# A change to a kernel

A Trainium2 kernel in raw Bass. Each change is traced through the code before it is run; then its result is given, and at the end why.

## The inputs

From the reference program:

~~~python
D_MODEL = 1024
BATCH = 1
SEQ = 1024
DEPTH = 2
N_EVEN = (DEPTH + 1) // 2
N_ODD = DEPTH // 2
HEAD_DIM = 64
EPS = 1e-6
A_WIDTH = D_MODEL // 2
A_EXPAND = 128
A_HEADS = A_WIDTH // A_EXPAND
A_HEAD_V = A_WIDTH // A_HEADS
A_CHUNK = 32
B_WIDTH = D_MODEL - A_WIDTH
B_HEADS = B_WIDTH // HEAD_DIM
DILATED_PATTERNS = ((128, 1), (512, 4), (2048, 16))
B_QBLOCK = 128
EVEN_IN = 4 * A_WIDTH + 3 * B_WIDTH
C_HEADS = D_MODEL // HEAD_DIM
C_KV_HEADS = 4
C_GROUP = C_HEADS // C_KV_HEADS
C_KV_WIDTH = C_KV_HEADS * HEAD_DIM
CMP_LEN = 32
CMP_STRIDE = 16
CMP_HIDDEN = 2 * HEAD_DIM
SLC_BLOCK = 64
SLC_TOPN = 8
SLC_QBLOCK = 32
WIN = 512
WIN_QBLOCK = 128
ODD_IN = D_MODEL + 6 * C_KV_WIDTH + 3 * C_HEADS
D_FF = -(-8 * D_MODEL // (3 * 256)) * 256
kernel_name = 'hybrid_hgrn2_dilated_nsa_trunk'
_drawn_inputs = setup_inputs
def setup_inputs(seed: int = 0) -> dict:
    key = jax.random.key(seed)
    ks = jax.random.split(key, 20)
    def nrm(k, shape, scale):
        return jax.random.normal(k, shape, jnp.float32) * scale
    def gain(k, shape):
        return 1.0 + 0.02 * jax.random.normal(k, shape, jnp.float32)
    return {
        'x': nrm(ks[0], (BATCH, SEQ, D_MODEL), 1.0),
        'attn_norm': gain(ks[1], (DEPTH, D_MODEL)),
        'ffn_norm': gain(ks[2], (DEPTH, D_MODEL)),
        'hy_w_in': nrm(ks[3], (N_EVEN, D_MODEL, EVEN_IN), D_MODEL ** -0.5),
        'hy_lb_logits': nrm(ks[4], (N_EVEN, A_WIDTH), 0.1),
        'hy_o_gain': gain(ks[5], (N_EVEN, A_WIDTH)),
        'hy_q_gain': gain(ks[6], (N_EVEN, HEAD_DIM)),
        'hy_k_gain': gain(ks[7], (N_EVEN, HEAD_DIM)),
        'hy_w_out': nrm(ks[8], (N_EVEN, D_MODEL, D_MODEL), D_MODEL ** -0.5),
        'nsa_w_in': nrm(ks[9], (N_ODD, D_MODEL, ODD_IN), D_MODEL ** -0.5),
        'nsa_q_gain': gain(ks[10], (N_ODD, HEAD_DIM)),
        'nsa_k_gain': gain(ks[11], (N_ODD, 3, HEAD_DIM)),
        'nsa_cmp_pe': nrm(ks[12], (N_ODD, 2, CMP_LEN, HEAD_DIM), 0.1),
        'nsa_cmp_w1': nrm(ks[13], (N_ODD, 2, CMP_LEN * HEAD_DIM, CMP_HIDDEN), (CMP_LEN * HEAD_DIM) ** -0.5),
        'nsa_cmp_w2': nrm(ks[14], (N_ODD, 2, CMP_HIDDEN, HEAD_DIM), CMP_HIDDEN ** -0.5),
        'nsa_w_out': nrm(ks[15], (N_ODD, D_MODEL, D_MODEL), D_MODEL ** -0.5),
        'ffn_w_gate': nrm(ks[16], (DEPTH, D_MODEL, D_FF), D_MODEL ** -0.5),
        'ffn_w_up': nrm(ks[17], (DEPTH, D_MODEL, D_FF), D_MODEL ** -0.5),
        'ffn_w_down': nrm(ks[18], (DEPTH, D_FF, D_MODEL), D_FF ** -0.5),
    }
def setup_inputs(seed=0):
    import zlib
    import numpy as np
    out = dict(_drawn_inputs(seed))
    spreads = {}
    factors = {'attn_norm': 3.107,
     'ffn_norm': 2.864,
     'hy_o_gain': 5.926,
     'hy_q_gain': 8.0,
     'hy_k_gain': 8.0,
     'nsa_q_gain': 8.0,
     'nsa_k_gain': 8.0}
    for name, (base, spread) in spreads.items():
        noise = np.random.default_rng([zlib.crc32(name.encode()), seed]).standard_normal(out[name].shape)
        drawn = base * np.exp(spread * noise) if base else spread * noise
        out[name] = __import__('jax').numpy.asarray(drawn.astype(out[name].dtype))
    for name, factor in factors.items():
        out[name] = (out[name] * factor).astype(out[name].dtype)
    return out
~~~

## The kernel

This version passes the check below. Parts that the changes do not touch are left out, as marked.

~~~python
import math
from contextlib import ExitStack
import concourse.bass as bass
import numpy as np
from concourse import mybir
F32 = mybir.dt.float32
F32R = mybir.dt.float32r
I32 = mybir.dt.int32
ALU = mybir.AluOpType
ACT = mybir.ActivationFunctionType
AX = mybir.AxisListType
P = 128
SEQ = 1024
DM = 1024
TT = SEQ // P
KD = DM // P
# ... lines 17 to 20 left out
BANK = 512
A_WIDTH = DM // 2
# ... lines 23 to 28 left out
KV_W = KV_HEADS * HD
# ... lines 30 to 38 left out
class Stage:
# ... lines 40 to 50 left out
    def sb(self, name, shape, dt=F32):
        return self.ctx.enter_context(self.nc.sbuf_tensor(f"{self.name}_{name}", shape, dt))
    def ps(self, name, shape, dt=F32):
        return self.ctx.enter_context(self.nc.psum_tensor(f"{self.name}_{name}", shape, dt))
    def sem(self, name):
        self.sems.append(self.nc.alloc_semaphore(f"{self.name}_{name}"))
# ... lines 57 to 61 left out
def mix_out_stage(nc, name, mixed, hT, w, x_sb, gain, ident, o_gain=None, o_gate=None, o_ss=None):
    a_hi, a_lo = hT
    M, H = "mixed", "next"
    order = [(M, 0), (M, 1), (M, 2), (M, 3), (H, 0), (H, 1), (M, 4), (H, 2), (M, 5), (H, 3), (M, 6), (H, 4), (M, 7), (H, 5),
             (H, 6), (H, 7)]
    nth = {job: n for n, job in enumerate(order)}
    pair = [(0, 0), (1, 0), (0, 1), (1, 1)]
    place = {tc: n for n, tc in enumerate(pair + [(t, c) for t in range(2, TT) for c in range(2)])}
    RW = 4
    with Stage(nc, name) as st:
# ... lines 72 to 117 left out
        def _(pe):
# ... lines 119 to 130 left out
            def products(t, c, k):
# ... lines 132 to 146 left out
            for k in range(KD):
                for t in range(2):
                    products(t, 0, k)
            transposes(M, 2)
            for k in range(KD):
                for t in range(2):
                    products(t, 1, k)
            for t in range(2, TT):
                if t + 1 < TT:
                    transposes(M, t + 1)
                for k in range(KD):
                    products(t, 0, k)
                if t == 2:
                    transposes(H, 0)
                for k in range(KD):
                    products(t, 1, k)
# ... lines 163 to 289 left out
def ffn_stage(nc, name, hT, w_gate, w_up, w_down, x_sb, out=None):
# ... lines 291 to 295 left out
    S = TT // 2
    R = 4
    PASSES = [(c, half) for c in range(DM // BANK) for half in range(2)]
    tiles, of_group = [], []
    for g, G in enumerate(GROUPS):
        of_group.append(range(len(tiles), len(tiles) + len(PASSES) * G))
        tiles += [(g, p, k) for p in range(len(PASSES)) for k in range(G)]
    with Stage(nc, name) as st:
# ... lines 304 to 313 left out
        acc_d = st.ps("acc_d", [P, S, BANK])
# ... lines 315 to 325 left out
        def last_of(f):
            for g, G in enumerate(GROUPS):
# ... lines 328 to 331 left out
        def _(sp):
# ... lines 333 to 358 left out
            if out is not None:
                ov = out.rearrange("o (t p) d -> p (o t) d", p=P)
                for p, (c, half) in enumerate(PASSES):
                    tiles_of, cols = slice(half * S, half * S + S), slice(c * BANK, (c + 1) * BANK)
                    sp.wait_ge(added, ((len(GROUPS) - 1) * len(PASSES) + p + 1) * S)
                    sp.dma_start(ov[:, tiles_of, cols], x_sb[:, tiles_of, cols]).then_inc(x_out, 16)
                sp.wait_ge(x_out, 16 * len(PASSES))
        @block.tensor
        def _(pe):
            def up(f):
                for m in range(2):
# ... lines 370 to 372 left out
                    for k in range(KD):
                        for w, h in ((w_hi, hT[0]), (w_hi, hT[1]), (w_lo, hT[0])):
                            for half in range(2):
                                end = k == KD - 1 and w is w_lo
                                ins = nc.tensor.matmul(acc[:, m, half, :].rearrange("p (t c) -> p t c", c=P), w[:, m, k, :],
                                                       h[:, half * S:(half + 1) * S, k, :],
# ... lines 379 to 381 left out
            def down(g):
                G = GROUPS[g]
                for n in of_group[g]:
                    _, p, k = tiles[n]
                    half = PASSES[p][1]
                    done = (g * len(PASSES) + p) * S
# ... lines 388 to 390 left out
                    for x in range(S):
                        t = half * S + x
                        if k == 0 and done:
                            pe.wait_ge(added, done + x + 1 - S)
                        rows = slice(t * P, (t + 1) * P)
# ... lines 396 to 408 left out
        def _(act):
# ... lines 410 to 414 left out
            def high_down(n):
                act.wait_ge(d_in[n % R], 16 * (n // R + 1))
                if n >= R:
                    g, p, k = tiles[n - R]
                    ended = g * len(PASSES) + p
                    if k == GROUPS[g] - 1:
                        act.wait_ge(down_done, (ended + 1) * S)
# ... lines 422 to 448 left out
        def _(dve):
# ... lines 450 to 457 left out
            def add(g, p):
                c, half = PASSES[p]
                for x in range(S):
                    dve.wait_ge(down_done, (g * len(PASSES) + p) * S + x + 1)
                    rows = x_sb[:, half * S + x, c * BANK:(c + 1) * BANK]
# ... lines 463 to 490 left out
def hgrn_stage(nc, proj, lb_logits, mixed, o_ss, ident):
# ... lines 492 to 500 left out
    with Stage(nc, "hg") as st:
# ... lines 502 to 510 left out
        qb2 = st.sb("qb", [P, 2, SEQ])
# ... lines 512 to 528 left out
        ps_o = st.ps("ps_o", [P, 1, BANK])
# ... lines 530 to 539 left out
        cols = lambda c0: proj[:, c0:c0 + A_WIDTH].rearrange("(t p) (i x v) -> p t i x v", p=P, x=2, v=V)
        q_cols, f_cols, v_cols = cols(0), cols(A_WIDTH), cols(2 * A_WIDTH)
# ... lines 542 to 552 left out
        def _(sp):
            with nc.allow_non_contiguous_dma(reason="a bound per partition"):
                sp.dma_start(lb0[:], lb_logits.rearrange("o (h k) -> k (o h)", k=P)).then_inc(lb_in, 16)
            def load_qf(it, x):
                for n, src in enumerate((f_cols, q_cols)):
# ... lines 558 to 570 left out
        def _(pool):
# ... lines 572 to 580 left out
            for n, h in enumerate(LEVELS):
# ... lines 582 to 585 left out
            for n, h in enumerate(LEVELS):
# ... lines 587 to 593 left out
            for n, h in enumerate(LEVELS):
# ... lines 595 to 616 left out
        def _(pe):
# ... lines 618 to 628 left out
            def scores(it, x, c):
# ... lines 630 to 637 left out
                for n in range(NB, NL):
                    g = lev2[:, x, n, c * P:(c + 1) * P]
                    nc.tensor.matmul(ps_n[:, 0, (1 + n - NB) * P:(2 + n - NB) * P], g, g, start=True, stop=True, skip_group_check=True)
                for s in range(D8):
                    pairs = near2[:, x, off[s]:off[s + 1]].rearrange("p (n c) -> p n c", c=width[s])[:, c * CB:(c + 1) * CB, :]
                    nc.tensor.matmul(ps_n[:, 0, 0:P].rearrange("p (n c) -> p n c", c=D8)[:, :, s:], pick[:, s, :], pairs,
                                     start=s == 0, stop=s == D8 - 1, skip_group_check=True)
# ... lines 645 to 647 left out
            def outputs(it, x, c):
# ... lines 649 to 653 left out
                for n in range(NL + 1):
                    ins = nc.tensor.matmul(ps_o[:, 0, 0:V], sm[:, c % 2, n, :], v[:, x, c, :], start=n == 0,
                                           stop=c == 0 and n == NL)
                if c:
                    ins = nc.tensor.matmul(ps_o[:, 0, 0:V], qb2[:, x, c * P:(c + 1) * P], state[:, c % 2, :], start=False, stop=True)
# ... lines 659 to 672 left out
        def _(act):
# ... lines 674 to 698 left out
            def take(it, x, c):
# ... lines 700 to 704 left out
                nc.scalar.activation(o_sq[:], ps_o[:, 0, 0:V], ACT.Square, accum_out=sums).then_inc(squared, 1)
                nc.scalar.activation(dst[:, c, bass.ds(it, 1), x, :].rearrange("p o v -> p (o v)"),
                                     ps_o[:, 0, 0:V], ACT.Copy).then_inc(o_taken, 1)
# ... lines 708 to 717 left out
        def _(dve):
# ... lines 719 to 730 left out
            def prepare(it, x, part):
# ... lines 732 to 734 left out
                qb, kl, near = qb2[:, x, :], kl2[:, x, :], near2[:, x, :]
# ... lines 736 to 750 left out
                elif part == 2:
# ... lines 752 to 757 left out
                    for n, h in enumerate(LEVELS):
# ... lines 759 to 763 left out
                elif part == 3:
                    for s in range(D8):
                        behind, key = near_of(b[:], s)
                        ins = nc.vector.tensor_tensor(near_s(s), behind, key, ALU.subtract)
# ... lines 768 to 770 left out
                    nc.vector.tensor_tensor(qb, qb, q[:], ALU.mult).then_inc(g_done, 1)
# ... lines 772 to 813 left out
def project_stage(nc, name, x_sb, gain, w, chunks, ident, x=None, rows=None):
    LP, LC = 32, SEQ // 32
    KH = 2 * KV_HEADS
    ROWS_AT = (10, 18)
    NC = len(chunks)
    N = NC * TT
    RW, R, RT = 4, 2 * KD, 2
    hs = [n for n in range(N) if chunks[n // TT][3] is not None]
    ns = [n for n in range(N) if chunks[n // TT][2] is not None]
    normed = [n for n in hs if chunks[n // TT][3][2] is not None]
    split = [n for n in hs if chunks[n // TT][3][5] is not None]
    jobs = [c for c in range(NC) if chunks[c][3] is not None and chunks[c][3][2] is not None]
    stored, total = {}, [0] * RT
    for i, n in enumerate(hs):
        _, _, _, _, whole, parts = chunks[n // TT][3]
        total[i % RT] += 32 * ((whole is not None) + (2 if parts is not None else 0))
        stored[n] = total[i % RT]
    with Stage(nc, name) as st:
# ... lines 832 to 835 left out
        tok = st.sb("tok", [P, 2, BANK])
# ... lines 837 to 840 left out
        if rows is not None:
            pos_i = st.sb("pos_i", [LP, LC], I32)
            pos = st.sb("pos", [LP, LC])
# ... lines 844 to 870 left out
        def width(n):
            return chunks[n // TT][3][1] * HD
# ... lines 873 to 883 left out
        def _(sp):
            def load(m):
                c, k = divmod(m, KD)
                col, cols = chunks[c][:2]
# ... lines 888 to 890 left out
                sp.dma_start(raw[:, m % RW, 0:cols], w[k * P:(k + 1) * P, col:col + cols]).then_inc(w_in[m % RW], 16)
            def store(n):
                t = n % TT
                _, _, natural, heads = chunks[n // TT]
# ... lines 895 to 898 left out
                if heads is not None:
                    i = hs.index(n)
                    _, count, _, _, whole, parts = heads
                    if parts is not None:
# ... lines 903 to 905 left out
                    for src, dst in ([(wholeT, whole)] if whole is not None else []) + (
                            [(hi, parts[0]), (lo, parts[1])] if parts is not None else []):
# ... lines 908 to 935 left out
            with nc.allow_non_contiguous_dma(reason="a gain per partition"):
                for c in jobs:
                    for e in range(2):
                        sp.dma_start(gains[e * HD:(e + 1) * HD, c:c + 1], chunks[c][3][2].rearrange("(d o) -> d o", o=1))\
# ... lines 940 to 959 left out
        def _(pe):
            def matmuls(n):
                c, t = divmod(n, TT)
                cols = chunks[c][1]
# ... lines 964 to 970 left out
                for k in range(KD):
# ... lines 972 to 975 left out
                    r_hi, r_lo = (y[:, m % R, 0:cols] for y in (w_hi, w_lo))
                    nc.tensor.matmul(acc[:, n % 4, 0:cols], x_hi, r_hi, start=k == 0, stop=False)
                    nc.tensor.matmul(acc[:, n % 4, 0:cols], x_hi, r_lo, start=False, stop=False)
                    ins = nc.tensor.matmul(acc[:, n % 4, 0:cols], x_lo, r_hi, start=False, stop=k == KD - 1)
                ins.then_inc(acc_done, 1)
            def transposes(n):
# ... lines 982 to 985 left out
                for j in range(width(n) // P):
                    ins = nc.tensor.transpose(tr[:, i % 2, j * P:(j + 1) * P], tok[:, i % 2, j * P:(j + 1) * P], ident[:])
# ... lines 988 to 1007 left out
        def _(act):
            def high(m):
                cols = chunks[m // KD][1]
# ... lines 1011 to 1013 left out
                nc.scalar.activation(w_hi[:, m % R, 0:cols], raw[:, m % RW, 0:cols], ACT.Copy).then_inc(hi_done, 1)
            def take_acc(n):
                _, _, natural, heads = chunks[n // TT]
# ... lines 1017 to 1039 left out
            def square_root(n):
                i = normed.index(n)
                act.wait_ge(ms_done, i + 1)
                hn = chunks[n // TT][3][1]
# ... lines 1044 to 1090 left out
        def _(dve):
            def low(m):
                cols = chunks[m // KD][1]
                dve.wait_ge(hi_done, m + 1)
                nc.vector.tensor_tensor(w_lo[:, m % R, 0:cols], raw[:, m % RW, 0:cols], w_hi[:, m % R, 0:cols].bitcast(F32),
                                        ALU.subtract).then_inc(lo_done, 1)
            def sums(n):
                i = normed.index(n)
                hn = chunks[n // TT][3][1]
# ... lines 1100 to 1104 left out
            def tokens(n):
                off, hn = chunks[n // TT][3][:2]
# ... lines 1107 to 1119 left out
                if n in normed:
                    nc.vector.tensor_tensor(tok[:, i % 2, 0:hn * HD].rearrange("p (h d) -> p h d", d=HD),
# ... lines 1122 to 1124 left out
                else:
                    nc.vector.tensor_copy(tok[:, i % 2, 0:hn * HD], src).then_inc(tok_done, 1)
# ... lines 1127 to 1145 left out
            def make_rows(n):
                slopes = rows[0][n][0]
                of, hi_, lo_ = row_parts(n)
                if n == 0:
                    dve.wait_ge(pos_done, 1)
                    nc.vector.tensor_copy(pos[:], pos_i[:]).then_inc(pos_done, 1)
                    dve.wait_ge(pos_done, 2)
                    nc.vector.tensor_copy(k_rows[:, 0, :, :], pos[:].rearrange("p (o c) -> p o c", o=1).to_broadcast([LP, KH, LC]))\
# ... lines 1154 to 1158 left out
                for i, slope in enumerate(slopes):
                    nc.vector.memset(of[:, 0, i, :], slope)
                    ins = nc.vector.tensor_scalar(of[:, 1, i, :], pos[:], -slope, 1.0, ALU.mult, ALU.mult)
# ... lines 1162 to 1175 left out
            for c in range(NC):
                scale = chunks[c][3][3] if c in jobs else 1.0
# ... lines 1178 to 1189 left out
                    make_rows(ROWS_AT.index(n))
                if rows is not None and n - 1 in ROWS_AT:
                    rows_low(ROWS_AT.index(n - 1))
                if n - 1 in split:
                    part(n - 1)
                if n in hs:
                    tokens(n)
class Branch:
    def __init__(self, kT, v, group, rows, cols, at, span, gate0=0, selected=False):
        self.kT, self.v, self.group, self.rows, self.cols, self.at = kT, v, group, rows, [c for c in cols if c is not None], at
        self.span, self.gate0, self.selected = span, gate0, selected
    def runs(self, dists):
        out = []
        for pos, d in enumerate(dists):
            if d in self.at:
                if out and out[-1][0] + out[-1][1] == pos:
                    out[-1][1] += 1
                else:
                    out.append([pos, 1])
        return out
def attention_stage(nc, name, n_heads, qT, branches, mixed, col0, ident, gates=None, selT=None):
    NB = len(branches)
    S = 4
    W = S * P
    V1 = HD + 1
    SEL0 = HA + 2
    TOP = 96
    TC = 32
    SETS = 2
    per_head = branches[0].group == 1
    H = 2 if per_head else GROUP
    ROUNDS = n_heads // H
    units = [(hh if per_head else br, hh, br, strip) for br in range(NB) for hh in range(H) for strip in range(TT // S)]
    U = len(units)
    chunks, of_unit = [], []
# ... lines 1225 to 1232 stand in the diff
        n0 = len(pieces)
        for x in range(S):
            i = strip * S + x
            k0 = max(0, i + 1 - branches[br].span)
            pieces += [(u, x, j, min(S, i + 1 - j), h) for h, j in enumerate(range(k0, i + 1, S))]
        pieces_of.append(range(n0, len(pieces)))
    M = len(pieces)
    last_of_set = [max(c for c in range(C) if units[chunks[c][0]][0] == s) + 1 for s in range(SETS)]
    last_of_head = [max(c for c in range(C) if units[chunks[c][0]][1] == h) + 1 for h in range(H)]
    AHEAD, EARLY = (4, 2) if per_head else (5, 3)
    R = 6
    RB = 3
    n_qa, n_qb, n_ka, n_kb = 2 + (selT is not None), 2, 2, 2
    links = 1 if gates is None else 2
    with Stage(nc, name) as st:
        qa, qb = (st.sb(n, [P, H, SEQ], F32R) for n in ("qa", "qb"))
        ka, kb = (st.sb(n, [P, SETS, SEQ], F32R) for n in ("ka", "kb"))
        v_raw = st.sb("v_raw", [P, SETS, TT, HD])
        v_hi, v_lo = (st.sb(n, [P, SETS, TT, V1], F32R) for n in ("v_hi", "v_lo"))
        base = st.sb("base", [P, SEQ])
        ident_r = st.sb("ident_r", [P, P], F32R)
        top = st.sb("top", [P, U, TC])
        turned = st.sb("turned", [P, U, TC])
        pr = st.sb("pr", [P, R, W])
        p_hi, p_lo = (st.sb(n, [P, R, W], F32R) for n in ("p_hi", "p_lo"))
        oT = st.sb("oT", [V1, 2, W])
        spent = st.sb("spent", [P, 2, W])
        rl = st.sb("rl", [P, U, S])
        sc = st.sb("sc", [P, U, S])
        o_sb = st.sb("o", [P, S, HD])
        dilated = gates is None
        more = st.sb("more", [P, 3, SEQ]) if dilated else None
        ps_m = st.ps("ps_m", [P, 2, BANK])
        ps_s = st.ps("ps_s", [P, RB, BANK])
        ps_o = st.ps("ps_o", [V1, 2, BANK])
        ps_t = st.ps("ps_t", [P, 1, BANK])
        qa_in, qb_in = ([st.sem(f"{x}_in{h}") for h in range(H)] for x in ("qa", "qb"))
        ka_in, kb_in = ([st.sem(f"{x}_in{s}") for s in range(SETS)] for x in ("ka", "kb"))
# ... lines 1271 to 1281 left out
        bias_tr_of = [ps_s[:, 0:2, :].rearrange("p a b -> p (a b)"), ps_m[:].rearrange("p a b -> p (a b)")]
        NBIAS = 1 if dilated else 2
        reach = ((128, 1), (512, 4), (2048, 16))
        maxima_at = {step: [] for step in range(-C, C)}
        for u in range(U):
            before = of_unit[u - 1]
            room = before[:len(before) - len(before) // 4]
            for x, m in enumerate(pieces_of[u]):
                early = room[x * len(room) // len(pieces_of[u])] - AHEAD - EARLY
                if u == 0 or (per_head and units[u][3] == 0):
                    early = of_unit[u][0] - AHEAD - EARLY - S + x * (S - 1) // S
                maxima_at[early].append(m)
        ends = {of_unit[u][-1]: u for u in range(U)}
        row_events = {}
        for u in range(U):
            row_events.setdefault(max(at for at in maxima_at if pieces_of[u][-1] in maxima_at[at]), []).append(u)
        split_at = {min(of_unit[u][0] for u in range(U) if units[u][0] == s) - 3: s for s in range(SETS)}
        first_of_set = {min(of_unit[u][0] for u in range(U) if units[u][0] == s): s for s in range(SETS)}
        def kv_of(it, s):
            b = branches[0 if per_head else s]
            vv = b.v.rearrange("(t p) (g d) -> p t g d", p=P, d=HD)
            if per_head:
                keys = [part.rearrange("(i s) r t -> i s r t", s=2)[bass.ds(it, 1), s, :, :] for part in b.kT]
                vs = vv.rearrange("p t (i s) d -> p t i s d", s=2)[:, :, bass.ds(it, 1), s, :]
            else:
                g = it
                keys = [part[bass.ds(g, 1), :, :] for part in b.kT]
                vs = vv[:, :, bass.ds(g, 1), :]
            return [x.rearrange("o r t -> (o r) t") for x in keys], vs.rearrange("p t o d -> p t (o d)")
        def events(at, it, c, last):
            return [(it, x) for x in at.get(c, [])] + ([] if last else [(it + 1, x) for x in at.get(c - C, [])])
        def ahead(it, c, last):
            return [(it, c)] if c < C else [] if last else [(it + 1, c - C)]
        def ended(it, c, first):
            if c >= 0:
                return [(it, ends[c])] if c in ends else []
            return [(it - 1, ends[c + C])] if not first and c + C in ends else []
# ... lines 1319 to 1327 left out
        def _(sp):
# ... lines 1329 to 1331 left out
            def load_qa(it, s):
                qv = q_of(it, s)
                for to, of in ((qa[0:HA, s, :], qv[0]), (qa[HA:HA + 2, s, :], qv[1][HD:HA, :])):
                    sp.dma_start(to.bitcast(F32), of).then_inc(qa_in[s], 16)
                if selT is not None:
                    blocks = selT[bass.ds(it, 1), :, :].rearrange("o r t -> (o r) t")
                    sp.dma_start(qa[SEL0:SEL0 + N_SLC, s, :].bitcast(F32), blocks).then_inc(qa_in[s], 16)
            def load_qb(it, s):
                qv = q_of(it, s)
                for to, of in ((qb[0:HD, s, :], qv[1][0:HD, :]), (qb[HD:P, s, :], qv[0][0:HD, :])):
                    sp.dma_start(to.bitcast(F32), of).then_inc(qb_in[s], 16)
            def load_ka(it, s):
                hi = kv_of(it, s)[0][0]
                for to, of in ((ka[0:HA, s, :], hi), (ka[HA:HA + 2, s, :], hi[HD:HA, :])):
                    sp.dma_start(to.bitcast(F32), of).then_inc(ka_in[s], 16)
            def load_kb(it, s):
                hi, lo = kv_of(it, s)[0]
                for to, of in ((kb[0:HD, s, :], hi), (kb[HD:P, s, :], lo)):
# ... lines 1350 to 1364 left out
            def load_row(it, back, u):
                _, hh, br, strip = units[u]
                sp.wait_ge(turned_done, it * U + (u + 1 - back * U))
                if br:
                    sp.nop(nofuse=True)
                    earlier = units.index((0, hh, 0, strip))
                    sp.wait_ge(s_done, it * C + (of_unit[earlier][-1] + 1 - back * C))
                to = qa[TOP:TOP + 1, hh, strip * W:(strip + 1) * W].rearrange("o (x c) -> o x c", c=P)
                for b in range(0, P, TC):
                    sp.dma_start(to[:, :, b:b + TC].bitcast(F32), turned[b:b + S, u, :]).then_inc(row_in[u], 16)
# ... lines 1375 to 1378 left out
            reload += [(min(last_of_set[s], C - 1), pv_done, last_of_set[s], load_v, s) for s in range(SETS)]
            for c in range(-C, 0):
                for u in row_events.get(c, []):
                    load_row(0, 0, u)
            with sp.Fori(1, ROUNDS) as it:
                for c in range(C):
                    for u in row_events.get(c, []):
                        load_row(it, 1, u)
                    for u in row_events.get(c - C, []):
                        load_row(it, 0, u)
                    for at, sem, done, load, s in reload:
                        if at == c:
                            sp.wait_ge(sem, it * C + done - C)
                            load(it, s)
            for c in range(C):
# ... lines 1394 to 1402 left out
                                    pattern=[[1, SEQ]], channel_multiplier=-SLC).then_inc(block_row, 1)
            pool.wait_ge(block_row, 2)
            nc.gpsimd.affine_select(out=base[:], in_=base[:], compare_op=ALU.is_ge, fill=0.0, base=SLC - 1 - SLC * SEL0,
                                    pattern=[[-1, SEQ]], channel_multiplier=SLC).then_inc(block_row, 1)
            if dilated:
                pool.wait_ge(bias_step, 15)
                nc.gpsimd.affine_select(out=temp(0), in_=more[:, 0, :], compare_op=ALU.is_ge, fill=NEG, base=SEQ - P,
                                        pattern=[[-1, SEQ]], channel_multiplier=1).then_inc(bias_done, 1)
            else:
                nc.gpsimd.memset(temp(0), 0.0).then_inc(bias_step, 1)
                pool.wait_ge(bias_step, 1)
                nc.gpsimd.affine_select(out=temp(0), in_=temp(0), compare_op=ALU.is_ge, fill=NEG, base=SEQ - P,
                                        pattern=[[-1, SEQ]], channel_multiplier=1).then_inc(bias_done, 1)
                pool.wait_ge(bias_done, 1)
                nc.gpsimd.affine_select(out=temp(1), in_=temp(0), compare_op=ALU.is_ge, fill=NEG, base=WIN - 1 - (SEQ - P),
                                        pattern=[[1, SEQ]], channel_multiplier=-1).then_inc(bias_done, 1)
        @block.tensor
        def _(pe):
            for n in range(NBIAS):
                pe.wait_ge(bias_done, n + 1)
                for d in range(TT):
                    at = SEQ - (d + 1) * P
                    ins = nc.tensor.transpose(bias_tr_of[n][:, d * P:(d + 1) * P], temp(n)[:, at:at + P], ident[:])
                ins.then_inc(bias_tr, 1)
            pe.wait_ge(setup, 7)
            pe.wait_ge(cols_done, NBIAS)
            def maxima(it, m):
                u, x, j, w, _ = pieces[m]
                s, hh, br, strip = units[u]
                i = strip * S + x
                if m == pieces_of[u][0] and strip == 0:
                    pe.wait_ge(qa_in[hh], (it + 1) * (16 * n_qa))
                    pe.wait_ge(ka_in[s], (it + 1) * (16 * n_ka))
                if not cold(it, m, 2):
                    pe.wait_ge(piece_done, it * M + m - 1)
# ... lines 1438 to 1446 stand in the diff
                        pe.wait_ge(qb_in[hh], (it + 1) * (16 * n_qb))
# ... lines 1448 to 1476 stand in the diff
                pe.wait_ge(o_free, it * U + u + 1)
                for n in range(S):
                    ins = nc.tensor.transpose(ps_t[:, 0, n * V1:(n + 1) * V1], oT[:, u % 2, n * P:(n + 1) * P],
                                              ident[0:V1, 0:V1])
                ins.then_inc(t_done, 1)
            for c in range(-C, 0):
                for m in maxima_at[c]:
                    maxima(0, m)
                if c + AHEAD >= 0:
                    scores(0, c + AHEAD)
            def body(it, first, last):
                for c in range(C):
                    todo = events(maxima_at, it, c, last)
                    half = (len(todo) + 1) // 2
                    for i, m in todo[:half]:
                        maxima(i, m)
                    for i, n in ahead(it, c + AHEAD, last):
                        scores(i, n)
                    for i, m in todo[half:]:
                        maxima(i, m)
                    values(it, c)
                    for i, u in ended(it, c - 2, first):
                        back(i, u)
                if last:
                    back(it, U - 1)
            rounds(pe, body)
        @block.scalar
        def _(act):
            nc.scalar.activation(ident_r[:], ident[:], ACT.Copy).then_inc(setup, 1)
            act.wait_ge(block_row, 3)
            for s in range(SETS):
                zero = 1.0 if branches[0 if per_head else s].selected else 0.0
                nc.scalar.activation(ka[HD:P, s, :], base[HD:P, :], ACT.Copy, scale=zero).then_inc(setup, 1)
            act.wait_ge(setup, 5)
# ... lines 1511 to 1523 stand in the diff
                nc.scalar.activation(p_hi[:, c % R, 0:w], pr[:, c % R, 0:w], ACT.Copy).then_inc(hi_done, 1)
            def evacuate(it, u):
                act.wait_ge(pv_done, it * C + of_unit[u][-1] + 1)
                if not cold(it, u, 2):
                    act.wait_ge(t_done, it * U + u - 1)
                nc.scalar.activation(oT[:, u % 2, :], ps_o[:, u % 2, :], ACT.Copy).then_inc(oT_done, 1)
            def split(it, s):
                act.wait_ge(v_in[s], it * 16 + 16)
                nc.scalar.activation(v_hi[:, s, :, 0:HD], v_raw[:, s, :, :], ACT.Copy).then_inc(v_hi_done, 1)
            for n in range(NBIAS):
                act.wait_ge(bias_done, n + 1)
                nc.scalar.activation(branches[n].rows[:], temp(n), ACT.Copy)
                act.wait_ge(bias_tr, n + 1)
                nc.scalar.activation(branches[n].cols[0][:], bias_tr_of[n], ACT.Copy).then_inc(cols_hi if dilated else cols_done, 1)
            split(0, 0)
            for c in range(3):
                exps(0, c)
            high(0, 0)
            def body(it, first, last):
                for c in range(C):
                    for i, s in events(split_events, it, c, last):
                        split(i, s)
                    for i, n in ahead(it, c + 3, last):
                        exps(i, n)
                    for i, n in ahead(it, c + 1, last):
                        high(i, n)
                    for i, u in ended(it, c - 1, first):
                        evacuate(i, u)
                if last:
                    evacuate(it, U - 1)
            rounds(act, body)
        @block.vector
        def _(dve):
            nc.vector.memset(qa[HD:P, :, :].bitcast(F32), 0.0).then_inc(setup, 1)
            nc.vector.memset(top[:], 0.0).then_inc(setup, 1)
            for to, value in ((v_hi, 1.0), (v_lo, 0.0)):
                nc.vector.memset(to[:, :, :, HD:V1].bitcast(F32), value)
            nc.vector.memset(o_sb[:], 0.0).then_inc(o_free, 1)
            if dilated:
# ... lines 1563 to 1567 left out
                for n, (reached, dilation) in enumerate(reach[1:]):
# ... lines 1569 to 1573 left out
                    nc.vector.scalar_tensor_tensor(b, df, float(reached), a, ALU.is_le, ALU.mult).then_inc(bias_step, 1)
                    dve.wait_ge(bias_step, at + 3)
                    nc.vector.tensor_tensor(c, c, b, ALU.add).then_inc(bias_step, 1)
                    dve.wait_ge(bias_step, at + 4)
                nc.vector.tensor_scalar(a, c, 0.0, NEG, ALU.is_equal, ALU.mult).then_inc(bias_step, 1)
                for n, count in enumerate((2, 3)):
                    at = 11 + 2 * n
                    nc.vector.tensor_scalar(b, c, float(count), math.log(count), ALU.is_equal, ALU.mult).then_inc(bias_step, 1)
                    dve.wait_ge(bias_step, at + 1)
                    nc.vector.tensor_tensor(a, a, b, ALU.add).then_inc(bias_step, 1)
                    dve.wait_ge(bias_step, at + 2)
                dve.wait_ge(cols_hi, 1)
                nc.vector.tensor_tensor(branches[0].cols[1][:], bias_tr_of[0], branches[0].cols[0][:].bitcast(F32), ALU.subtract)\
                    .then_inc(cols_done, 1)
            def maximum(it, m):
                u, x, j, w, half = pieces[m]
                at = half * S + x
                _, _, br, strip = units[u]
                far = strip * S + x - j
                masked = branches[br].runs([far - y for y in range(w)])
                if masked and not cold(it, m, 2):
                    dve.wait_ge(piece_done, it * M + m - 1)
                dve.wait_ge(m_done, it * M + m + 1)
                if masked:
                    dve.nop(nofuse=True)
                    rows = branches[br].rows[:, SEQ - (far + 1) * P:SEQ - (far + 1 - w) * P]
                    nc.vector.tensor_tensor_reduce(spent[:, m % 2, 0:w * P], ps_m[:, m % 2, 0:w * P], rows.bitcast(F32), 1.0, 2 * NEG,
                                                   ALU.add, ALU.max, top[:, u, at:at + 1]).then_inc(piece_done, 1)
                else:
                    nc.vector.tensor_reduce(top[:, u, at:at + 1], ps_m[:, m % 2, 0:w * P], AX.X, ALU.max).then_inc(piece_done, 1)
                if m == pieces_of[u][-1]:
                    dve.wait_ge(piece_done, it * M + m + 1)
                    nc.vector.tensor_tensor(top[:, u, 0:S], top[:, u, 0:S], top[:, u, half * S:half * S + S], ALU.max)\
                        .then_inc(top_done, 1)
                    dve.wait_ge(top_done, it * U + u + 1)
                    if not cold(it, 0, 1):
# ... lines 1610 to 1616 stand in the diff
            def output(it, u):
                _, hh, br, strip = units[u]
                done = (it * U + u) * links
                tiles = mixed[:, strip * S:(strip + 1) * S, col0:col0 + n_heads * HD]
                dst = tiles.rearrange("p t (i s d) -> p t i s d", s=H, d=HD)[:, :, bass.ds(it, 1), hh, :]
                dst = dst.rearrange("p t o d -> p t (o d)")
                bank = ps_t[:, 0, 0:S * V1].rearrange("p (t d) -> p t d", d=V1)
                dve.wait_ge(t_done, it * U + u + 1)
                nc.vector.reciprocal(rl[:, u, :], bank[:, :, HD]).then_inc(step, 1)
                dve.wait_ge(step, done + 1)
                if gates is None:
                    nc.vector.tensor_tensor(dst, bank[:, :, 0:HD], bcast(rl[:, u, :].rearrange("p (t o) -> p t o", o=1), HD),
                                            ALU.mult).then_inc(o_free, 1)
                    return
                g = gates[:, strip * S:(strip + 1) * S, branches[br].gate0:branches[br].gate0 + n_heads]
                g = g.rearrange("p t (i s) -> p t i s", s=H)[:, :, bass.ds(it, 1), hh].rearrange("p t o -> p (t o)")
                nc.vector.tensor_tensor(sc[:, u, :], rl[:, u, :], g, ALU.mult).then_inc(step, 1)
                dve.wait_ge(step, done + 2)
                nc.vector.tensor_tensor(o_sb[:], bank[:, :, 0:HD], bcast(sc[:, u, :].rearrange("p (t o) -> p t o", o=1), HD),
                                        ALU.mult).then_inc(o_free, 1)
                dve.wait_ge(o_free, it * U + u + 2)
                nc.vector.tensor_tensor(dst, o_sb[:], dst, ALU.add)
            def split(it, s):
                dve.wait_ge(v_hi_done, it * SETS + s + 1)
                nc.vector.tensor_tensor(v_lo[:, s, :, 0:HD], v_raw[:, s, :, :], v_hi[:, s, :, 0:HD].bitcast(F32),
                                        ALU.subtract).then_inc(v_lo_done, 1)
            for c in range(-C, 0):
                for m in maxima_at[c]:
                    maximum(0, m)
            split(0, 0)
            low(0, 0)
            def body(it, first, last):
                for c in range(C):
                    for i, s in events(split_events, it, c, last):
                        split(i, s)
# ... lines 1652 to 1660 left out
def compress_select_stage(nc, kvT, pe, w1, w2, k_gain, gate_cols, qT, gates, selT, mixed, ident, slopes):
# ... lines 1662 to 1669 left out
    with Stage(nc, "cmpsel") as st:
# ... lines 1671 to 1694 left out
        both = st.sb("both", [P, G, 1 + CMP_PAD])
# ... lines 1696 to 1699 left out
        ps_s = st.ps("ps_s", [P, 2, 2 * BANK])
        ps_t = st.ps("ps_t", [P, 2, BANK])
        ps_o = st.ps("ps_o", [P, 2, BANK])
# ... lines 1703 to 1717 left out
        def _(sp):
            with nc.allow_non_contiguous_dma(reason="rows of 256 bytes"):
                sp.dma_start(pes[:], pe.rearrange("v (e l) d -> l v e d", e=2)).then_inc(pe_in, 16)
            for v, done in ((0, k_in), (1, v_in)):
# ... lines 1722 to 1724 left out
                for half in range(2):
                    rows = slice(half * HD, half * HD + HD)
# ... lines 1727 to 1733 left out
            for n in range(2):
                tok = slice(n * BANK, (n + 1) * BANK)
                for half in range(2):
                    of = qT[:, 0:HD, tok].rearrange("(j e) r t -> e r j t", e=2)[half]
                    sp.dma_start(q[half * HD:half * HD + HD, :, tok], of).then_inc(q_in[n], 16)
# ... lines 1739 to 1781 left out
        def _(te):
# ... lines 1783 to 1789 left out
            for v, done in ((0, k_in), (1, v_in)):
                te.wait_ge(done, 64)
                for l in range(HALF):
                    windows = t_in[:, v, l:l + CMP_STRIDE * (NW + 1) + 1:CMP_STRIDE]
                    ins = nc.tensor.matmul(ps_s[:, 0, v * BANK:v * BANK + NW + 2], w1s[:, v, l, :], windows, start=l == 0,
# ... lines 1795 to 1798 left out
            for g in range(G):
                ins = nc.tensor.matmul(ps_o[0:CMP_PAD, 0, g * HD:(g + 1) * HD], hid_k[:, g, :], w2s[:, 0, :], start=True, stop=True)
            ins.then_inc(c_ready, 1)
            te.wait_ge(hid_done, 2)
            for g in range(G):
                ins = nc.tensor.matmul(ps_o[:, 1, g * HD:(g + 1) * HD], hid_v[:, g, :, :].rearrange("p e n -> p (e n)"), w2s[:, 1, :],
# ... lines 1805 to 1812 left out
            def scores(i):
# ... lines 1814 to 1817 left out
                for m in range(PAIRS):
                    ins = nc.tensor.matmul(ps_s[:, i % 2, m * P:(m + 1) * P], q[:, m, i * P:(i + 1) * P], kcp[:, m // 2, :],
# ... lines 1820 to 1829 left out
            def values(i):
# ... lines 1831 to 1835 left out
                for m in range(PAIRS):
                    ins = nc.tensor.matmul(ps_o[:, m // 4, (m % 4) * P:(m % 4 + 1) * P], pt[:, i % 2, m, :], vcp[:, m // 2, :],
# ... lines 1838 to 1850 left out
            for i in range(FIRST, TT):
                ins = nc.tensor.transpose(ps_s[0:G * N_SLC, 0, (i - FIRST) * P:(i - FIRST + 1) * P],
# ... lines 1853 to 1855 left out
        def _(act):
# ... lines 1857 to 1859 left out
            for v in range(2):
                act.wait_ge(hid_ready, v + 1)
                nc.scalar.activation(pb[:, v:v + 1], ps_s[:, 0, v * BANK + NW:v * BANK + NW + 1], ACT.Copy).then_inc(pb_done, 1)
                act.wait_ge(pb_done, v + 1)
                of = ps_s[:, 0, v * BANK:v * BANK + NW]
# ... lines 1865 to 1871 left out
            nc.scalar.activation(sq[:], ps_o[0:CMP_PAD, 0, 0:G * HD].rearrange("p (g d) -> p g d", d=HD), ACT.Square).then_inc(sq_done, 1)
# ... lines 1873 to 1878 left out
            for half in range(2):
                rows = slice(half * HD, half * HD + HD)
                nc.scalar.activation(vcp[rows, :, rows], ps_o[rows, 1, 0:G * HD].rearrange("p (g d) -> p g d", d=HD), ACT.Copy)\
# ... lines 1882 to 1900 left out
            nc.scalar.activation(blocks[:, FIRST * P:SEQ], ps_s[0:G * N_SLC, 0, 0:SEQ - FIRST * P], ACT.Copy).then_inc(selT_taken, 1)
        @block.vector
        def _(dve):
            nc.vector.memset(force[:], 0.0).then_inc(force_set, 1)
            dve.wait_ge(force_set, 1)
            for i in range(FIRST, TT):
                for half in range(2):
                    cur = 2 * i + half
                    rows = slice(half * SLC, (half + 1) * SLC)
# ... lines 1910 to 1921 left out
            for half in range(2):
                ins = nc.vector.tensor_tensor(ktok[:, :, half, :], ps_o[0:CMP_PAD, 0, 0:G * HD].rearrange("p (g d) -> p g d", d=HD),
# ... lines 1924 to 1928 left out
            for half in range(2):
                rows = slice(half * HD, half * HD + HD)
                nc.vector.tensor_scalar(kcp[rows, :, rows], ps_t[rows, 0, 0:NW].rearrange("p (g n) -> p g n", n=CMP_PAD),
                                        gain[rows, 0:1], None, ALU.mult).then_inc(kcp_done, 1)
            def maxima(i):
# ... lines 1934 to 1937 left out
                nc.vector.tensor_tensor(s[:, i % 2, :, :], ps_s[:, i % 2, :].rearrange("p (h n) -> p h n", n=CMP_PAD),
# ... lines 1939 to 1984 left out
            def output(i):
                dve.wait_ge(o_done, i + 1)
                dve.wait_ge(norm, 4)
                nc.vector.tensor_tensor(mixed[:, i, :].rearrange("p (h d) -> p h d", d=HD),
                                        ps_o[:].rearrange("p b (h d) -> p (b h) d", d=HD),
# ... lines 1990 to 2002 left out
def trunk(nc, x, attn_norm, ffn_norm, hy_w_in, hy_lb_logits, hy_o_gain, hy_q_gain, hy_k_gain, hy_w_out, nsa_w_in,
# ... lines 2004 to 2006 left out
    def dram(name, shape):
        return nc.dram_tensor(name, shape, F32).ap()
    def dram_parts(name, shape):
        return [dram(f"{name}_{part}", shape) for part in ("hi", "lo")]
    def some(parts, first, count=4):
        return [part[first:first + count, :, :] for part in parts]
# ... lines 2013 to 2020 left out
    with ExitStack() as whole:
        def sb(ctx, name, shape, dt=F32):
            return ctx.enter_context(nc.sbuf_tensor(name, shape, dt))
        def parts(ctx, name, shape):
            return [ctx.enter_context(nc.sbuf_tensor(f"{name}_{part}", shape, F32R)) for part in ("hi", "lo")]
# ... lines 2026 to 2033 left out
        def natural(col, function=ACT.Copy):
            return (col, BANK, (0, BANK, proj0[:, col:col + BANK], function), None)
        at = 4 * A_WIDTH
# ... lines 2037 to 2041 left out
        with ExitStack() as c:
# ... lines 2043 to 2045 left out
            with ExitStack() as c2:
                rows, cols = sb(c2, "dil_rows", [P, SEQ], F32R), parts(c2, "dil_cols", [P, SEQ])
                at = 4 * A_WIDTH + 2 * B_HEADS * HD
                dilated = Branch(k0T, proj0[:, at:at + B_HEADS * HD], 1, rows, cols, range(TT), TT)
# ... lines 2050 to 2057 left out
        def keys_values(n):
            col = DM + 2 * KV_W + n * BANK
            return (col, BANK, (KV_W, KV_W, proj1[:, col + KV_W:col + BANK], ACT.Copy),
# ... lines 2061 to 2065 left out
        with ExitStack() as c:
            mixed, hi = mixed_of(c, "m1")
            with ExitStack() as c2:
# ... lines 2069 to 2073 left out
                for mask in ("causal", "window"):
                    masks.append((sb(c2, f"{mask}_rows", [P, SEQ], F32R), [sb(c2, f"{mask}_cols", [P, SEQ], F32R), None]))
# ... lines 2076 to 2085 left out
def kernel(**inputs):
# ... lines 2087 to 2090 left out
    for name in _INS:
        a = np.ascontiguousarray(inputs[name])
        arrays[f"in_{name}"] = a
        args.append(nc.dram_tensor(f"in_{name}", a.shape, mybir.dt.from_np(a.dtype), kind="ExternalInput").ap())
    args.append(nc.dram_tensor("out_x", (1, SEQ, DM), F32, kind="ExternalOutput").ap())
    trunk(nc, *args)
    return _run(nc, [arrays], core_ids=[0]).results[0]["out_x"]
~~~

## The check

Each version is built for the chip and then run in the instruction-level simulator with its race detector on. The run must end, and the outputs must be finite and agree with the reference within bounds. A version can fail by a data race, a semaphore race, a deadlock, NaN or inf, wrong values, a read of memory that it has not written, or a refusal by the build. The simulator fills memory that was never written with NaN and refuses most reads of bytes that still belong to an earlier tile. The race detector takes semaphore waits and drains, with what follows from them, as order. Queue order serves between TensorE's matmuls and transposes, except in the row-tile case below; on another engine it does not order a compute instruction's write after an earlier compute instruction's read, whatever the distance. It also counts as data races, when nothing orders them, two engines on one PSUM bank and 32-partition quadrant, reads included; two matmuls from different row tiles of one tiling mode into one bank and quadrant; and two Pool instructions in which different Q7 cores both read or both write the same 16 partitions, the cores being counted from each operand's start partition. A wait on an engine's compute instruction covers its earlier compute instructions. Most reads of SBUF or PSUM bytes last written under another tensor's name are refused, padding included.

## Change 1, to the kernel above

~~~diff
--- before.py
+++ after.py
@@ -1225,8 +1225,18 @@
     for u, (_, _, br, strip) in enumerate(units):
         own = range(strip * S, strip * S + S)
         keys = [own[0]] + [j for j in range(own[-1] + 1) if j != own[0] and j + branches[br].span > own[0]]
-        of_unit.append(range(len(chunks), len(chunks) + len(keys)))
-        chunks += [(u, j, max(j, own[0]), min(own[-1], j + branches[br].span - 1)) for j in keys]
+        spans = [(j, max(j, own[0]), min(own[-1], j + branches[br].span - 1)) for j in keys]
+        banks = []
+        for j, i0, i1 in sorted(spans, key=lambda s: s[1] - s[2]):
+            w = i1 - i0 + 1
+            room = [b for b in banks if b[1] + w <= S]
+            if not room:
+                room = [[[], 0]]
+                banks += room
+            room[0][0].append((j, i0, i1, room[0][1]))
+            room[0][1] += w
+        of_unit.append(range(len(chunks), len(chunks) + len(banks)))
+        chunks += [(u, parts, w * P) for parts, w in banks]
     C = len(chunks)
     pieces, pieces_of = [], []
     for u, (_, _, br, strip) in enumerate(units):
@@ -1438,9 +1448,8 @@
                 nc.tensor.matmul(ps_m[:, m % 2, 0:w * P], qa[0:TOP, hh, i * P:(i + 1) * P], ka[0:TOP, s, j * P:(j + w) * P])\
                     .then_inc(m_done, 1)
             def scores(it, c):
-                u, j, i0, i1 = chunks[c]
+                u, parts, _ = chunks[c]
                 s, hh, br, strip = units[u]
-                w = i1 - i0 + 1
                 if c == of_unit[u][0]:
                     pe.wait_ge(row_in[u], (it + 1) * 64)
                     if strip == 0:
@@ -1448,29 +1457,32 @@
                         pe.wait_ge(kb_in[s], (it + 1) * (16 * n_kb))
                 if not cold(it, c, RB):
                     pe.wait_ge(p_done, it * C + c - RB + 1)
-                tok, key = slice(i0 * P, (i1 + 1) * P), slice(j * P, (j + 1) * P)
-                parts = [(kb[:, s, key], qb[:, hh, tok], 0, w), (ka[0:TOP + 1, s, key], qa[0:TOP + 1, hh, tok], 0, w)]
-                for pos, n in branches[br].runs([i - j for i in range(i0, i1 + 1)]):
-                    at = (i0 + pos - j) * P
-                    parts += [(ident_r[:], x[:, at:at + n * P], pos, n) for x in branches[br].cols]
-                for x, (lhsT, rhs, pos, n) in enumerate(parts):
-                    ins = nc.tensor.matmul(ps_s[:, c % RB, pos * P:(pos + n) * P], lhsT, rhs, start=x == 0,
-                                           stop=x == len(parts) - 1, skip_group_check=True)
+                for j, i0, i1, at in parts:
+                    w = i1 - i0 + 1
+                    tok, key = slice(i0 * P, (i1 + 1) * P), slice(j * P, (j + 1) * P)
+                    products = [(kb[:, s, key], qb[:, hh, tok], 0, w), (ka[0:TOP + 1, s, key], qa[0:TOP + 1, hh, tok], 0, w)]
+                    for pos, n in branches[br].runs([i - j for i in range(i0, i1 + 1)]):
+                        col = (i0 + pos - j) * P
+                        products += [(ident_r[:], x[:, col:col + n * P], pos, n) for x in branches[br].cols]
+                    for x, (lhsT, rhs, pos, n) in enumerate(products):
+                        ins = nc.tensor.matmul(ps_s[:, c % RB, (at + pos) * P:(at + pos + n) * P], lhsT, rhs, start=x == 0,
+                                               stop=x == len(products) - 1, skip_group_check=True)
                 ins.then_inc(s_done, 1)
             def values(it, c):
-                u, j, i0, i1 = chunks[c]
+                u, parts, _ = chunks[c]
                 s, hh, br, strip = units[u]
-                w = (i1 - i0 + 1) * P
-                t0 = (i0 - strip * S) * P
                 if c in first_of_set:
                     pe.wait_ge(v_lo_done, it * SETS + s + 1)
                 if c == of_unit[u][0] and not cold(it, u, 2):
                     pe.wait_ge(oT_done, it * U + u - 1)
                 pe.wait_ge(lo_done, it * C + c + 1)
-                for x, (vx, px) in enumerate(((v_hi, p_hi), (v_lo, p_hi), (v_hi, p_lo))):
-                    ins = nc.tensor.matmul(ps_o[:, u % 2, t0:t0 + w], vx[:, s, j, :], px[:, c % R, 0:w],
-                                           start=x == 0 and c == of_unit[u][0], stop=x == 2 and c == of_unit[u][-1],
-                                           skip_group_check=True)
+                for j, i0, i1, at in parts:
+                    w = (i1 - i0 + 1) * P
+                    t0 = (i0 - strip * S) * P
+                    for x, (vx, px) in enumerate(((v_hi, p_hi), (v_lo, p_hi), (v_hi, p_lo))):
+                        ins = nc.tensor.matmul(ps_o[:, u % 2, t0:t0 + w], vx[:, s, j, :], px[:, c % R, at * P:at * P + w],
+                                               start=x == 0 and c == of_unit[u][0], stop=x == 2 and c == of_unit[u][-1],
+                                               skip_group_check=True)
                 ins.then_inc(pv_done, 1)
             def back(it, u):
                 pe.wait_ge(oT_done, it * U + u + 1)
@@ -1511,13 +1523,13 @@
             for s in range(SETS):
                 nc.scalar.activation(ka[TOP:TOP + 1, s, :], base[TOP:TOP + 1, :], ACT.Copy, scale=0.0, bias=-1.0).then_inc(setup, 1)
             def exps(it, c):
-                w = (chunks[c][3] - chunks[c][2] + 1) * P
+                w = chunks[c][2]
                 act.wait_ge(s_done, it * C + c + 1)
                 if not cold(it, c, R):
                     act.wait_ge(lo_done, it * C + c - R + 1)
                 nc.scalar.activation(pr[:, c % R, 0:w], ps_s[:, c % RB, 0:w], ACT.Exp).then_inc(p_done, 1)
             def high(it, c):
-                w = (chunks[c][3] - chunks[c][2] + 1) * P
+                w = chunks[c][2]
                 act.wait_ge(p_done, it * C + c + 1)
                 if not cold(it, c, R):
                     act.wait_ge(pv_done, it * C + c - R + 1)
@@ -1610,7 +1622,7 @@
                         dve.wait_ge(row_in[u], it * 64)
                     nc.vector.transpose(turned[:, u, :], top[:, u, :]).then_inc(turned_done, 1)
             def low(it, c):
-                w = (chunks[c][3] - chunks[c][2] + 1) * P
+                w = chunks[c][2]
                 dve.wait_ge(hi_done, it * C + c + 1)
                 nc.vector.tensor_tensor(p_lo[:, c % R, 0:w], pr[:, c % R, 0:w], p_hi[:, c % R, 0:w].bitcast(F32),
                                         ALU.subtract).then_inc(lo_done, 1)
~~~

### Trace

1. Hunks in order.
- Hunk 1: `chunks` becomes `(u, parts, width)`. Key spans are packed into banks of at most `S` = 4 token tiles; `of_unit` and `C` shrink.
- Hunks 2 and 3: `scores` loops over parts and writes `ps_s[:, c % RB, (at+pos)*P:...]`; each part's first product has `start`.
- Hunk 3: `values` loops over parts, reads `p_hi`/`p_lo` at `at*P` and accumulates into `ps_o[:, u % 2, t0:t0+w]`.
- Hunks 4 and 5: `exps`, `high` and `low` take `w = chunks[c][2]`.
No buffer is added or resized.

2. Packing, span 8. Strip 0 has keys 0,1,2,3 of widths 4,3,2,1. Key 0 fills a bank; key 1 opens one (3); key 2 fits neither and opens a third; key 3 joins key 1 at offset 3. Banks: [0], [1,3], [2]. Strip 1 has keys 4,0,1,2,3 (width 4 each), then 5 (3), 6 (2), 7 (1): [4],[0],[1],[2],[3],[5,7],[6], 7 chunks. The window span is in a left-out line; `WIN` = 512 suggests 5. With 5, strip 1 has widths 4:4, 0:1, 1:2, 2:3, 3:4, 5:3, 6:2, 7:1. The stable sort gives 4,3,2,5,1,6,0,7 and the banks [4],[3],[2,0],[5,7],[1,6], 5 chunks. No bank exceeds 4 tiles, so nothing passes column 512.

3. Does `start=x == 0` for a second part in `ps_s` destroy the first? Chunk [1,3]: key 1 writes columns 0:384 with start, then the rest of its products accumulate. Key 3 starts at 384:512, which clears the bits of the whole bank. The Trainium skill's PSUM page says `first_mm` clears bits, not data, and key 1 has no product left to add. Key 3's later products find bits set on 384:512 only, which is where they write. The bias products use `(at + pos) * P` for the output and the separate name `col` for the mask source, so the two offsets do not mix. This holds.

4. Does the reader see only written columns? `exps` reads `0:w` with `w` the bank's sum; offsets are contiguous from 0, and both full-width products of each part cover them. `s_done` is incremented once per chunk on the last matmul, after all parts in order, so ACT does not touch the bank during the second part.

5. `values` is the sharper question: `start=x == 0 and c == of_unit[u][0]` sits inside the parts loop. If the first chunk had two parts, the second start would clear the bits of columns already summed. The first in sorted order is key `own[0]`: it leads `keys`, has width 4 whenever span is at least 4, and the sort is stable. It fills its bank alone. So there is one start, covering `ps_o` columns 0:512, and every later part adds. For the last window chunk [1,6], `stop` is raised twice, on t 0:256 and on 256:512; the skill says `last_mm` has no effect, and `skip_group_check=True` is given. Products of `vx[:, s, j, :]` with `at*P` pair key with its own columns.

6. Schedule, dilated: lengths 3,7,3,7 and C = 20, starts 0,3,10,13, AHEAD 4, EARLY 2. Maxima of u0: -10,-10,-9,-8. u1, room 0..2: -6 to -4. u2: 0,0,1,2. u3: 4,4,4,5,5,5,6,6. Next round's u0 comes at 10..12 and u1 at 14..16. All keys lie in `range(-C, C)` and piece order is monotone, so the `piece_done` and `m_done` counts keep their meaning.

7. Is a row ready before its scores? Chunk 3 (u1) is now scored at step -1, or 19 of the previous round, and waits on `row_in[1]`. Its last maxima are at -4 or 16, and SP calls `load_row` at -4 or 16. Could SP be held by the `v` reload at `min(20, 19)` = 19, which waits for the values of chunk 19 that follow that score on PE? The row at 16 precedes it in SP's order, so there is no cycle. u3's row is at 6 and its score at 9. The reload for set 0 is at 10 and waits for values 9, while next-round u0's row is at 12.

8. Schedule, NSA: four heads of 3+7, then four of 3+5, C = 72, AHEAD 5, EARLY 3. u0: -12..-10; u1: -8..-6, first score (chunk 3) at -2; u2: -5,-4,-2,-1, score 10 at step 5; u3: 2..4, score 13 at 8. Middle: u8 25..29, score 40 at 35; u9 32..34, score 43 at 38. Last: u14 51..54, u15 56..58, next u0 at 60. Monotone and in range. At step 71 SP loads u2's row before the set 1 `v` reload; PE issues u2's maximum in the first half, before `values(71)`.

9. Overwrites of the row `qa[TOP]`. For br 1, `load_row` waits for `s_done` of the earlier unit: u8 at 29 waits for chunk 2, scored long before. For next-round br 0, the maxima need the reloaded `qa`. The reload entries for q and k are left out; `last_of_head` is recomputed from `chunks[c][0]` and gives 10 and 20, or 48, 56, 64, 72. Each is at or before the next round's first maxima for that head (10 and 20; 60, 67, 77, 87), so a reload there still fits.

10. Rings and unit ends. `scores` waits for `p_done` of c-3; at PE step c that is `exps(c+2)` for AHEAD 5, issued by ACT at step c-1. `high` waits for `pv_done` of c-6, `exps` for `lo_done` of c-6; both increment once per chunk. Shortest unit is 3: `evacuate` runs at end+1, `back` at end+2, and the next `back` is at least 3 steps on, after the previous output's `o_free`. The last unit has 5 or 7 chunks, so no other unit ends in the final two steps and `if last: back(it, U - 1)` suffices. The DVE body is left out; it is unchanged and keyed by the same helpers.

11. Sets: `split_at` becomes -3 and 7 (dilated), -3 and 37 (NSA), distinct. `v_hi` of set 0 is rewritten at step 17 after `v_in`, itself after `pv_done` of chunk 9. Values at 10 wait for `v_lo_done`. Ordered.

12. Operand legality: same memories and dtypes, free offsets at multiples of 128 floats, output inside one bank. Other readers of `chunks` in print use only element 0.

13. Weighing: no fault found. The riskiest new access is the multi-part accumulation into `ps_o`, closed by the width-descending stable sort that leaves the first chunk one full-width part; next is the whole-bank start in `ps_s`, closed by part-by-part completion. Remaining doubt lies in the left-out reload and DVE lines. The forecast is a pass.

Verdict before the run: it passes the check (chance of passing: 87 in 100).

### Result

The version failed with a data race.

~~~text
PsumBankConflict: PSUM bank conflict (core 0): PE WRITE(at0_ps_s) and the earlier Activation READ(at0_ps_s) both use PSUM bank 3, partitions 0-31, and nothing orders them: the earlier instruction is Activation instruction #376 and engine PE is only synchronized with Activation instructions through #375.
Prior Instruction I-6005 : ACT Activation wait:S[at0_lo_done]>=14 out=[dt.float32@at0_pr_set+512:[[3072, 128], [1, 256]]] in=[dt.float32@at0_ps_s_set+512:[[1536, 128], [1, 256]], 0, 1, 0] func=ActivationFunctionType.Exp  update:S[at0_p_done]++1
Current Instruction I-5160 :  PE Matmult wait:S[at0_p_done]>=19 out=[dt.float32@at0_ps_s_set+512:[[1536, 128], [1, 384]]] in=[dt.float32r@at0_qb_set+128:[[2048, 128], [1, 384]], dt.float32r@at0_kb_set+128:[[2048, 128], [1, 128]]] start_tensor_calc=True stop_tensor_calc=False tile_size=(128, 128) tile_position=(0, 0) 
~~~

## Trying a fix

The Activation read is `exps` of chunk 19, round 0: `lo_done` >= 14 is 19 - 6 + 1, and offset 512 is slot 19 % 3 = 1. The matmul is `scores` of chunk 1, round 1: `p_done` >= 19 is 20 + 1 - 3 + 1, also slot 1. It needs 20. Slots use `c % RB`, which restarts each round, while waits look back exactly `RB` chunks. Packing in hunk 1 makes the dilated `C` 20 instead of 24; 20 is divisible by neither `RB` = 3 nor `R` = 6, so `pr`, `p_hi` and `p_lo` have the same slip. The ring lengths must divide `C`. Waiting for the true slot owner would not serve `R` = 6: `exps` of next-round chunk 0 would wait for `low(18)`, whose `high(18)` ACT issues later. Allocations stay unchanged because left-out scratch views may likely use them.

~~~diff
--- before.py
+++ after.py
@@ -1251,6 +1251,6 @@
     last_of_head = [max(c for c in range(C) if units[chunks[c][0]][1] == h) + 1 for h in range(H)]
     AHEAD, EARLY = (4, 2) if per_head else (5, 3)
-    R = 6
-    RB = 3
+    R = max(r for r in (4, 5, 6) if C % r == 0)
+    RB = max(r for r in (2, 3) if C % r == 0)
     n_qa, n_qb, n_ka, n_kb = 2 + (selT is not None), 2, 2, 2
     links = 1 if gates is None else 2
@@ -1264,6 +1264,6 @@
         top = st.sb("top", [P, U, TC])
         turned = st.sb("turned", [P, U, TC])
-        pr = st.sb("pr", [P, R, W])
-        p_hi, p_lo = (st.sb(n, [P, R, W], F32R) for n in ("p_hi", "p_lo"))
+        pr = st.sb("pr", [P, 6, W])
+        p_hi, p_lo = (st.sb(n, [P, 6, W], F32R) for n in ("p_hi", "p_lo"))
         oT = st.sb("oT", [V1, 2, W])
         spent = st.sb("spent", [P, 2, W])
@@ -1274,5 +1274,5 @@
         more = st.sb("more", [P, 3, SEQ]) if dilated else None
         ps_m = st.ps("ps_m", [P, 2, BANK])
-        ps_s = st.ps("ps_s", [P, RB, BANK])
+        ps_s = st.ps("ps_s", [P, 3, BANK])
         ps_o = st.ps("ps_o", [V1, 2, BANK])
         ps_t = st.ps("ps_t", [P, 1, BANK])
~~~

Dilated `C` = 20 takes `R` = 5 and `RB` = 2; the likely NSA count 72 keeps 6 and 3. Every wait then names its slot's last owner across rounds. At PE step c, `scores(c+4)` needs `exps(c+2)`, issued at ACT step c-1; that needs `low(c-3)`, so no cycle appears. Packing and memory totals remain. The remaining risk is a hidden fault in left-out reload or DVE lines under the shorter rounds. Chance of passing: 85 in 100.

The patched version passed the check.

The run confirms that ring lengths dividing `C` remove the conflict, in a check without a chip. The patch cures the fault and keeps the packing. The dilated stage gives up one `ps_s` slot and one slot each of `pr`, `p_hi` and `p_lo`, all still allocated, so `scores` may run only two chunks ahead of `exps`. "The ring lengths must divide `C`" holds only while slots restart each round and waits look back one ring length. Keeping the allocations rested on a guess at left-out lines, and the NSA count of 72 rests on a window span that stands in a left-out line. No hunk was tested alone.

## Why change 1 failed

A slot picked by the index inside a round and a wait that looks back one ring length in a count over all rounds agree only when the round's length is a multiple of the ring's. This rule comes from the code. Before the change each dilated head had 4 + 8 chunks, so `C` was 24, a multiple of 3 and of 6. The Trainium skill's PSUM page makes the unordered pair a bank conflict, and a chip is exposed: the matmul can collide with or overwrite scores not yet read.

The trace in hindsight. Step 10 went wrong: "`scores` waits for `p_done` of c-3". It took the wait's number as the slot's previous user and never crossed a round boundary with it. Step 6 had already written C = 20, and `RB = 3` and `R = 6` are printed. Taking chunks 0 and 1 of round 1 would have shown it: slot 0 was last used by chunk 18 and slot 1 by chunk 19, while the waits 18 and 19 cover the exps only through chunks 17 and 18.

"`high` waits for `pv_done` of c-6, `exps` for `lo_done` of c-6" has the same gap: round 1's chunk 0 has global index 20 and waits for chunk 14, but slot 0 was last used by chunk 18. Step 13 then named the accumulation as the main risk and left doubt on left-out lines, when the deciding lines were printed.

To carry over. When a change alters the number of ring users per round, and slots come from the per-round index while waits look back one ring depth in a count over all rounds, check that the new number is a multiple of every ring depth, or that each wait still covers the last user of its slot; run the first chunks of round 1 against the last of round 0.
